# A change to a kernel

A Trainium2 kernel in Tile. Each change is traced through the code before it is run; then its result is given, and at the end why.

## The inputs

From the reference program:

~~~python
D_MODEL = 2048
BATCH = 1
SEQ = 128
DEPTH = 1
DEC_BATCH = 1
DEC_SEQ = 512
PAST_LEN = 128
GRID_W = 64
D_MIX = D_MODEL
D_A = D_MIX // 2
HEAD_A = 64
N_HEADS_A = D_A // HEAD_A
D_B = D_MIX - D_A
N_GROUPS_B = 8
HEAD_B = D_B // N_GROUPS_B
CHUNK = 128
DECAY_LORA = 64
A_LORA = 64
GATE_LORA = 160
C_SHIFT = 3 * D_A + DECAY_LORA + A_LORA + GATE_LORA
P_IN = C_SHIFT + 2 * D_B
D_FF = -(-8 * D_MODEL // (3 * 256)) * 256
RMS_EPS = 1e-6
GN_EPS = HEAD_A * 1e-5
LN_EPS = 1e-5
F32 = jnp.float32
kernel_name = 'hymba_rwkv7_gmlp_flow_step'
_drawn_inputs = setup_inputs
def setup_inputs(seed: int = 0) -> dict:
    key = jax.random.key(seed)
    ks = jax.random.split(key, 32)
    nrm = lambda k, shape, s: jax.random.normal(k, shape, F32) * s
    L = DEPTH
    return {
        'x_prompt': nrm(ks[0], (BATCH, SEQ, D_MODEL), 1.0),
        'x_sample': nrm(ks[1], (DEC_BATCH, DEC_SEQ, D_MODEL), 1.0),
        'state_rwkv': nrm(ks[2], (DEC_BATCH, DEPTH, 2, N_HEADS_A, HEAD_A, HEAD_A), 1.0),
        'c': nrm(ks[3], (DEC_BATCH, D_MODEL), 1.0),
        'c_ctx': nrm(ks[4], (D_MODEL,), 1.0),
        'w_mod': nrm(ks[5], (L, D_MODEL, 6 * D_MODEL), 0.5 * D_MODEL ** -0.5),
        'b_mod': nrm(ks[6], (L, 6 * D_MODEL), 0.02),
        'norm1_g': 1.0 + nrm(ks[7], (L, D_MODEL), 0.05),
        'w_in': nrm(ks[8], (L, D_MODEL, P_IN), D_MODEL ** -0.5),
        'mu_shift': jax.random.uniform(ks[9], (L, 4, C_SHIFT), F32, 0.0, 0.5),
        'w0': jax.random.uniform(ks[10], (L, 2, D_A), F32, -4.0, 1.0),
        'w2': nrm(ks[11], (L, 2, DECAY_LORA, D_A), 0.5 * DECAY_LORA ** -0.5),
        'a0': nrm(ks[12], (L, 2, D_A), 0.5),
        'a2': nrm(ks[13], (L, 2, A_LORA, D_A), 0.5 * A_LORA ** -0.5),
        'g2': nrm(ks[14], (L, GATE_LORA, D_A), GATE_LORA ** -0.5),
        'k_k': 0.85 + nrm(ks[15], (L, D_A), 0.05),
        'k_a': 1.0 + nrm(ks[16], (L, D_A), 0.05),
        'r_k': nrm(ks[17], (L, N_HEADS_A, HEAD_A), 0.1),
        'gn_w': 1.0 + nrm(ks[18], (L, N_HEADS_A, HEAD_A), 0.05),
        'gn_b': nrm(ks[19], (L, N_HEADS_A, HEAD_A), 0.02),
        'gmlp_ln_g': 1.0 + nrm(ks[20], (L, N_GROUPS_B, HEAD_B), 0.05),
        'gmlp_ln_b': nrm(ks[21], (L, N_GROUPS_B, HEAD_B), 0.02),
        'w_spatial': nrm(ks[22], (L, N_GROUPS_B, CHUNK, CHUNK), CHUNK ** -0.5),
        'b_spatial': 1.0 + nrm(ks[23], (L, N_GROUPS_B, CHUNK), 0.05),
        'w_out': nrm(ks[24], (L, D_MIX, D_MODEL), D_MIX ** -0.5),
        'norm2_g': 1.0 + nrm(ks[25], (L, D_MODEL), 0.05),
        'w_ffn_gate': nrm(ks[26], (L, D_MODEL, D_FF), D_MODEL ** -0.5),
        'w_ffn_up': nrm(ks[27], (L, D_MODEL, D_FF), D_MODEL ** -0.5),
        'w_ffn_down': nrm(ks[28], (L, D_FF, D_MODEL), D_FF ** -0.5),
        'final_norm_g': 1.0 + nrm(ks[29], (D_MODEL,), 0.05),
    }
def setup_inputs(seed=0):
    import zlib
    import numpy as np
    out = dict(_drawn_inputs(seed))
    spreads = {}
    factors = {'gn_w': 7.082,
     'gn_b': 21.765,
     'gmlp_ln_g': 7.976,
     'gmlp_ln_b': 31.368,
     'b_spatial': 7.773,
     'norm2_g': 4.023}
    for name, (base, spread) in spreads.items():
        noise = np.random.default_rng([zlib.crc32(name.encode()), seed]).standard_normal(out[name].shape)
        drawn = base * np.exp(spread * noise) if base else spread * noise
        out[name] = __import__('jax').numpy.asarray(drawn.astype(out[name].dtype))
    for name, factor in factors.items():
        out[name] = (out[name] * factor).astype(out[name].dtype)
    return out
~~~

## The kernel

This version passes the check below. Parts that the changes do not touch are left out, as marked.

~~~python
import itertools
import math
from contextlib import ExitStack
import concourse.bass as bass
import concourse.tile as tile
from concourse import mybir
from concourse.masks import make_identity
from concourse._compat import with_exitstack
F32 = mybir.dt.float32
F32R = mybir.dt.float32r
BF16 = mybir.dt.bfloat16
AF = mybir.ActivationFunctionType
# ... lines 13 to 16 left out
P = 128
D = 2048
KB = D // P
T = 640
NT = T // P
HALF = T // 2
CH = 64
NCH = T // CH
# ... lines 25 to 28 left out
DA = 1024
NPAIR = DA // P
# ... lines 31 to 36 left out
LEAD = 2
AMIN = 1.5
ADIV = 12.0
RAW = 4
SMIN = 3.0
GRAN = (1, 3)
SDIV = 9.0
# ... lines 44 to 50 stand in the diff
NREC = 8
CHK = (3, 3, 4, 4, 4, 4)
POOLK = (3,)
LAG = 4
LAST_LAG = 3
ROWO = 4
RAWB = 13
# ... lines 58 to 65 left out
C_MU = 0
# ... lines 67 to 78 left out
F_R, F_G, F_X, F_Z, F_T, REC = 0, 128, 256, 384, 512, 576
class Op:
# ... lines 81 to 83 left out
    def run_of(x):
        n = 1
        for step, count in reversed(list(x.ap)[1 if x.space != DRAM else 0:]):
            if step != n:
# ... lines 88 to 90 left out
    def __init__(self, eng, name, fn, args, kw):
# ... lines 92 to 94 left out
        rest = [x for k, x in [*enumerate(args), *kw.items()] if ap(x) and not any(x is y for y in outs)]
# ... lines 96 to 117 left out
class Kept:
    def __init__(self, pool, bufs=1):
        self.pool, self.bufs, self.past = pool, bufs, {}
    def tile(self, shape, dtype, name, tag=None, bufs=None):
        kw = dict(tag=tag) if tag else {}
        t = self.pool.tile(shape, dtype, name=name, **kw, **({"bufs": bufs} if bufs else {}))
        old = self.past.setdefault(tag or name, [])
        old.append(t.tensor.name)
        if len(old) > (bufs or self.bufs):
            PRED[t.tensor.name] = old[-1 - (bufs or self.bufs)]
        return t
# ... lines 129 to 135 left out
class Ring:
    def __init__(self, pool, tag, bufs):
        self.pool, self.tag, self.bufs, self.live = pool, tag, bufs, []
# ... lines 139 to 142 left out
    def tile(self, shape, dtype, name):
        assert self.free()
        t = self.pool.tile(shape, dtype, tag=self.tag, name=name, bufs=self.bufs)
        self.live.append([t, False])
        return t
    def done(self, t):
        for e in self.live:
            if e[0] is t:
                e[1] = True
class Slots:
# ... lines 153 to 158 left out
    def tile(self, shape, dtype, name):
        tag = self.idle.pop(0)
        t = self.pool.tile(shape, dtype, tag=tag, name=name)
        self.busy[id(t)] = tag, t
        return t
    def done(self, t):
        self.idle.append(self.busy.pop(id(t))[0])
def queue(q):
    while True:
        yield lambda: bool(q)
        yield from q.pop(0)
class Task:
    def __init__(self, gen, prio):
        self.gen, self.prio, self.item, self.over = gen, prio, None, False
        self.step()
    def step(self):
        try:
            self.item = next(self.gen)
            if isinstance(self.item, Op):
                self.item = [self.item]
        except StopIteration:
            self.item, self.over = None, True
    def rank(self):
        return self.prio() if callable(self.prio) else self.prio
class Lister:
    HAND, DRAIN, LAND, RATE = 0.15, 0.2, 1.3, 280e3
    def __init__(self, wide):
        self.clock = dict.fromkeys(("PE", "DVE", "ACT", "POOL", "SP", "DMA"), 0.0)
        self.written, self.used, self.tasks, self.tiling = {}, {}, [], (P, P)
        self.wide = Task(wide, 0)
        self.tasks.append(self.wide)
# ... lines 190 to 209 left out
    def emit(self, task):
        for o in task.item:
# ... lines 212 to 221 left out
            done = end + self.DRAIN * (o.eng == "PE")
            for n in o.writes:
                self.written[n] = (done, by)
            for n in o.reads | o.writes:
                self.used.setdefault(n, {})[by] = done
        task.step()
    def pick(self, eng, tasks):
        now = self.clock[eng]
        c = [(self.ready(t.item), t.rank(), i, t) for i, t in enumerate(tasks)]
        if eng == "PE":
            small = [x for x in c if x[3] is not self.wide and x[0] + SLACK * (x[3].item[0].tiling != self.tiling or self.tiling == (P, P)) <= now]
            wide = [x for x in c if x[3] is self.wide and x[0] <= now]
# ... lines 234 to 239 left out
            if small and (not wide or len(small) >= TOGETHER or now - min(small)[0] >= PATIENCE):
                return now, min(small)[3]
            if wide:
                return now, self.wide
        start = min(max(now, x[0]) for x in c)
        return start, min((x for x in c if max(now, x[0]) <= start), key=lambda x: (x[1], x[0], x[2]))[3]
    def run(self, last=False):
        while not self.wide.over or last:
            for t in self.tasks:
                while callable(t.item) and t.item():
                    t.step()
# ... lines 251 to 254 left out
            if not by:
                assert last
# ... lines 257 to 259 left out
def flow_step(ctx: ExitStack, tc, x_prompt, x_sample, state_rwkv, c, c_ctx, w_mod, b_mod,
# ... lines 261 to 264 left out
    V, S, G, TE = nc.vector, nc.scalar, nc.gpsimd, nc.tensor
# ... lines 266 to 273 left out
    cp = ctx.enter_context(tc.tile_pool(name="const", bufs=1))
    dp = ctx.enter_context(tc.tile_pool(name="dram", bufs=1, space=DRAM))
    cbx = ExitStack()
    cb = cbx.enter_context(tc.tile_pool(name="constb", bufs=1))
# ... lines 278 to 280 left out
    for h in range(2):
        s = slice(CH * h, CH * h + CH)
# ... lines 283 to 286 left out
    V.tensor_tensor_scan(out=mask[:, CH:P], data0=ones16, data1=I2, initial=0.0,
                         op0=ALU.mult, op1=ALU.add)
# ... lines 289 to 295 left out
    def bcast(col, like):
        for _ in like.shape[2:]:
            col = col.unsqueeze(2)
        return col.to_broadcast(list(like.shape))
# ... lines 300 to 302 left out
    modc = {g: cp.tile([P, KB, 2], F32, name=f"modc{g}") for g in (2, 3, 4, 5)}
    cT = cb.tile([P, 2 * KB + 32], F32, name="cT")
    d_o = dp.tile([KB, P, T], F32, name="d_o")
    d_x1 = dp.tile([KB, P, T], F32, name="d_x1")
# ... lines 307 to 313 left out
    st = ctx.enter_context(tc.tile_pool(name="st", bufs=3, side="right"))
    def split(src, nk):
        n = 512 // nk
        raw = st.tile([P, nk, n], F32, tag="raw", name="raw", bufs=3)
        hi = st.tile([P, nk, n], F32R, tag="hi", name="hi")
        lo = st.tile([P, nk, n], F32R, tag="lo", name="lo")
        nc.sync.dma_start(raw, src.rearrange("(k p) n -> p k n", p=P))
        S.copy(hi, raw)
        V.tensor_sub(lo, raw, hi.bitcast(F32))
        return hi, lo
    def mod_cols(pspool, ms, out, tag="pt"):
        pt = pspool.tile([P, 4, P], F32, tag=tag, name="ptm")
        for cb in range(4):
            TE.transpose(pt[:, cb, :], ms[:, cb * P:(cb + 1) * P], ident)
        src = pt.rearrange("p cb (j r) -> p j cb r", r=32)
        for v in range(2):
# ... lines 330 to 345 stand in the diff
                mybir.DependencyClass.NoSync, mybir.DependencyReason.DATA), reason="chain")
    hp = ExitStack()
    hpool = hp.enter_context(tc.tile_pool(name="hpool", bufs=1))
    junk = hpool.tile([P, D], F32, tag="h_hi", name="junk")
    xall = hpool.tile([P, NT, D], F32, tag="h_lo", name="xall")
# ... lines 351 to 357 stand in the diff
        p0b = ph.enter_context(tc.tile_pool(name="p0b", bufs=2))
        wmp = ph.enter_context(tc.tile_pool(name="wmp", bufs=5))
        psx = ExitStack()
        ps0 = psx.enter_context(tc.tile_pool(name="ps0", bufs=6, space=PSUM))
        for t in range(NT):
            nc.sync.dma_start(xall[:, t, :], xrows(t))
# ... lines 364 to 372 left out
        S.activation(th0, crow, AF.Tanh, scale=0.5)
        V.tensor_scalar(th0, th0, 0.5, 0.5, op0=ALU.mult, op1=ALU.add)
        V.tensor_mul(crow, crow, th0)
        pc = ps0.tile([P, 4, P], F32, tag="pt", name="pc")
        TE.transpose(pc[:, 0, 0:32], crow, ident[0:32, 0:32])
        G.memset(cT, 0.0)
        cT3 = cT[:, 0:2 * KB].rearrange("p (k v) -> p k v", v=2)
        V.tensor_copy(cT3[:, :, 0], pc[:, 0, 0:16])
        V.tensor_copy(cT3[:, :, 1], pc[:, 0, 16:32])
        xnT = p0.tile([P, KB, T], F32, name="xnT")
        for t in range(NT):
            xt = xall[:, t, :]
            ss = p0b.tile([P, 1], F32, name="ss")
            S.activation(junk, xt, AF.Square, accum_out=ss)
# ... lines 387 to 390 left out
            for q in range(4):
                pt = ps0.tile([P, 4, P], F32, tag="pt", name="ptx")
                for b in range(4):
                    TE.transpose(pt[:, b, :], xt[:, (4 * q + b) * P:(4 * q + b + 1) * P], ident)
                (S.copy if q % 2 else V.tensor_copy)(xnT[:, 4 * q:4 * q + 4, t * P:(t + 1) * P], pt)
        pp = ps0.tile([P, 4, P], F32, tag="pt", name="pp")
        TE.transpose(pp[:, 0, 0:48], rowC, ident[0:48, 0:48])
        bmod = p0.tile([P, 2, KB], F32, name="bmod")
# ... lines 399 to 422 left out
        def params():
            pp = ptE.tile([P, 4, P], F32, tag="ptE", name="pp")
            TE.transpose(pp[:, 0, :], rowA, ident)
            TE.transpose(pp[:, 1, :], rowB, ident)
            V.tensor_copy(prm[:, 0:nA], pp[:, 0, 0:nA])
            V.tensor_copy(prm[:, nA:C_N1], pp[:, 1, 0:C_N1 - nA])
            V.tensor_copy(prm[:, C_N2:NPRM], pp[:, 1, C_N2 - nA:NPRM - nA])
        psx.close()
# ... lines 431 to 437 stand in the diff
            pm = pm_.tile([P, 512], F32, tag="pmod", name=f"pm{g}")
            V.memset(pm, 0.0)
            for q in range(4):
                wt = wmp.tile([P, 4, 512], F32, tag="wmod", name="wt")
                nc.sync.dma_start(wt, w_mod[0, 512 * q:512 * q + 512, g * D + 512 * j:g * D + 512 * j + 512]
                                  .rearrange("(i p) n -> p i n", p=P))
                for i in range(4):
                    k = 2 * (4 * q + i)
                    TE.matmul(pm[32 * i:32 * i + 2, :], cT[:, k:k + 2], wt[:, i, :],
# ... lines 447 to 449 left out
            S.copy(ms, pm)
            yield
            pt = ptE.tile([P, 4, P], F32, tag="ptE", name="ptm")
            for cb in range(4):
                TE.transpose(pt[:, cb, :], ms[:, cb * P:(cb + 1) * P], ident)
            m = mc[:, g, 4 * j:4 * j + 4, :]
            V.tensor_reduce(out=m, in_=pt.rearrange("p cb (i r) -> p cb r i", r=32)[:, :, 0:2, :],
                            axis=AX.X, op=ALU.add)
            V.tensor_tensor(out=m, in0=m, in1=bc(bmod[:, g, 4 * j:4 * j + 4]), op=ALU.add)
# ... lines 459 to 473 stand in the diff
            for kb in range(4 * j, 4 * j + 4):
                hf = p0b.tile([P, T], F32, name="hf")
                for (lo, hi, v) in SEG:
                    V.tensor_scalar(hf[:, lo:hi], xnT[:, kb, lo:hi], mc[:, 1, kb, v:v + 1],
                                    mc[:, 0, kb, v:v + 1], op0=ALU.mult, op1=ALU.add)
                S.copy(h_hi[:, kb, :], hf)
                V.tensor_sub(h_lo[:, kb, :], hf, h_hi[:, kb, :].bitcast(F32))
            prods = products(j)
            if j == 1:
                rows()
            if j == 2:
                params()
# ... lines 486 to 492 stand in the diff
    osl = lambda h: slice(64 * (1 - h), 64 * (1 - h) + 64)
    lo32 = lambda h: slice(64 * (1 - h), 64 * (1 - h) + 32)
    hi32 = lambda h: slice(64 * (1 - h) + 32, 64 * (1 - h) + 64)
    scan1 = bk.tile([P, HALF], BF16, name="scan1", bufs=1)
    V.memset(scan1, 1.0)
    V.memset(scan1.rearrange("p (c t) -> p c t", t=CH)[:, :, 0:1], 0.0)
    waM = bk.tile([P, 2, T], F32R, name="waM", bufs=1)
    c0l = bk.tile([P, 27], F32, name="c0l", bufs=1)
    c0c = bk.tile([P, 27], F32, name="c0c", bufs=1)
    def mucol(m, b):
        col = C_MU + 24 * m + b if b < 24 else (C_MU2 + 2 * m + b - 24 if b < 26 else C_MU3 + m)
        return prm[:, col:col + 1]
    for (dst, a, n) in ((slice(0, 24), C_MU, 24), (slice(24, 26), C_MU2, 2), (slice(26, 27), C_MU3, 1)):
        V.tensor_add(c0c[:, dst], prm[:, a:a + n], prm[:, a + n:a + 2 * n])
        V.tensor_add(c0l[:, dst], prm[:, a + 2 * n:a + 3 * n], prm[:, a + 3 * n:a + 4 * n])
# ... lines 508 to 510 left out
    w0h = bk.tile([P, 32], F32, name="w0h", bufs=1)
    V.tensor_scalar_mul(w0h, prm[:, C_W0:C_W0 + 32], 0.5)
    kah = bk.tile([P, 8], F32, name="kah", bufs=1)
    V.tensor_scalar_mul(kah, prm[:, C_KA:C_KA + 8], 0.5)
    ka1 = bk.tile([P, 8], F32, name="ka1", bufs=1)
# ... lines 516 to 519 left out
    class Mixer:
        def __init__(self):
            self.q, self.left, self.budget, self.done, self.apart = [], 0.0, 0.0, 0, False
# ... lines 523 to 526 left out
        def run(self, budget, many=True):
            if self.apart and not many or wide[0] < self.hold:
# ... lines 529 to 531 left out
            while self.budget > 0 and self.q:
                try:
                    c = next(self.q[0])
                    if isinstance(c, int):
                        self.hold, self.budget = wide[0] + c, 0.0
# ... lines 537 to 542 left out
                except StopIteration:
                    self.q.pop(0)
                    self.done += 1
# ... lines 546 to 550 left out
                self.run(1e9)
            self.left = self.budget = 0.0
        def finish(self, i):
            self.until(lambda: self.done > i)
        def until(self, ready):
            while self.q and not ready():
# ... lines 557 to 563 stand in the diff
            yield oS.activation(dst[:, lo:hi], pr[:, lo:hi], AF.Copy, scale=(c0c if v else c0l)[:n, b:b + 1])
        def add(o, i, m):
            return oV.scalar_tensor_tensor(out=o, in0=i, scalar=mucol(m, b)[:n, :], in1=o, op0=ALU.mult, op1=ALU.add)
        d3, q3 = v3(dst), v3(pr)
        yield add(d3[:, :, 1:CH], q3[:, :, 0:CH - 1], 0)
        yield add(d3[:, :, 0:CH - 1], q3[:, :, 1:CH], 1)
        yield add(dst[:, 576:577], pr[:, 575:576], 0)
        yield add(dst[:, 575:576], pr[:, 576:577], 1)
        yield add(dst[:, CH:LAT], pr[:, 0:LAT - CH], 2)
        yield add(dst[:, 0:LAT - CH], pr[:, CH:LAT], 3)
    def low_rank(pr, b, n):
        z = bk.tile([P, T], F32, tag="zr", name="zl", bufs=2)
        yield from shifted(z, pr, b, n)
# ... lines 577 to 588 left out
    def head_sums(src, evac):
        for hf in range(2):
            s = slice(HALF * hf, HALF * hf + HALF)
# ... lines 592 to 595 left out
            slots.done(ps)
    def turned(src, dst, name):
        for (t0, t1) in ((0, 4), (4, 5)):
# ... lines 599 to 601 left out
            yield oS.copy(dst[:, t0:t1, :], ps[:, 0:t1 - t0, :])
            slots.done(ps)
    class Pair:
        pass
    pairs = [Pair() for _ in range(NPAIR)]
    def take_r(pr, p, read):
        o = pairs[p]
        zr = bk.tile([P, T], F32, tag="zr", name="zr", bufs=2)
        yield from shifted(zr, pr, p)
        o.zr = zr
    def take_v(pr, p, read):
        o = pairs[p]
        yield lambda: done["zv"] == p
        o.zv = bk.tile([P, T], F32, tag="zv", name="zv", bufs=1)
        yield from shifted(o.zv, pr, 16 + p)
        read()
        vt = bp.tile([P, NT, P], F32, tag="vt", name="vt", bufs=1)
        yield from turned(o.zv, vt, "pvt")
        yield oQ.dma_start(d_vt[p, 0].rearrange("(q t) v -> t q v", t=P), vt)
        yield oQ.dma_start(c3(d_vt[p, 1]), c3(d_vt[p, 0])[:, ::-1])
    def take_k(pr, p, read):
        o = pairs[p]
        o.GB, o.dd = {}, {}
        zk = bk.tile([P, T], F32, tag="zk", name="zk")
        yield from shifted(zk, pr, 8 + p)
        read()
        nkk = bk.tile([P, T], F32, tag="nkk", name="nkk", bufs=1)
        yield oV.tensor_scalar_mul(nkk, zk, prm[:, C_KK + p:C_KK + p + 1])
        sq = bk.tile([P, T], F32, tag="t1", name="sqk", bufs=2)
# ... lines 631 to 634 left out
        rk = gs.tile([P, NT, 2], F32, name="rk")
        yield oV.tensor_scalar_max(rk, pn, 1e-24)
        slots.done(pn)
        yield oG.tensor_tensor(out=rk, in0=rk, in1=bcast(mhalf, rk), op=ALU.pow)
        rb = bp.tile([P, NT, 2, CH], F32, tag="t2", name="rb", bufs=1)
        yield oS.copy(rb, rk.unsqueeze(3).to_broadcast([P, NT, 2, CH]))
        for (c0, c1) in ((0, 4), (4, 5)):
# ... lines 642 to 644 left out
            s = slice(c0 * P, c1 * P)
            yield oV.scalar_tensor_tensor(out=nkk[:, s], in0=nkk[:, s], scalar=-1.0,
                                         in1=ps[:, 0:c1 - c0, :].rearrange("p t c -> p (t c)"), op0=ALU.mult, op1=ALU.mult)
            slots.done(ps)
        fs = bk.tile([P, T], F32, tag="fs", name="fs", bufs=1)
        for d in range(2):
            rev = (lambda ap: ap[:, :, ::-1]) if d else (lambda ap: ap)
            last = 0 if d else CH - 1
            sg = bk.tile([P, T], F32, tag="t1", name="sg", bufs=2)
            tha = bp.tile([P, T], F32, tag="t3", name="tha", bufs=1)
            for hf in range(2):
                s = slice(HALF * hf, HALF * hf + HALF)
                for h, dst in enumerate((sg, tha)):
# ... lines 658 to 660 left out
                    yield [oT.matmul(ps, w[:, h, :], waM[:, h, s], start=i == 0, stop=i == 1) for i, w in enumerate(wl[p, d])]
                    c = 16 * h + 8 * d + p
                    yield oS.activation(dst[:, s], ps, AF.Tanh, scale=0.5, bias=w0h[:, c:c + 1])
                    slots.done(ps)
            del wl[p, d]
            yield oS.activation(sg, sg, AF.Copy, scale=0.5, bias=0.5)
            L = bp.tile([P, T], F32, tag="t2", name="L", bufs=1)
            for lo in (0, HALF):
                s = slice(lo, lo + HALF)
                o_, i_ = (L[:, s][:, ::-1], sg[:, s][:, ::-1]) if d else (L[:, s], sg[:, s])
                yield oV.tensor_tensor_scan(out=o_, data0=scan1, data1=i_, initial=0.0, op0=ALU.mult, op1=ALU.add)
            gam = bk.tile([P, T], F32, tag="t1", name="gam", bufs=2)
# ... lines 673 to 677 left out
            yield lambda: gone["R"] == n
            R = bz.tile([P, NCH, 2, CH], F32, tag="R", name="R")
            ra = rev(R[:, :, 0, :])
# ... lines 681 to 686 left out
            f = fs if d == 0 else bk.tile([P, T], F32, tag="t1", name="f", bufs=2)
            yield oS.activation(f, tha, AF.Identity, scale=kah[:, p:p + 1], bias=ka1[:, p:p + 1])
            zr = o.zr
            yield oV.tensor_mul(rev(R[:, :, 1, :]), v3(zr), g3)
            yield oQ.dma_start(d_S[p, :, d, :, F_R:F_R + P], R.rearrange("p c s t -> p c (s t)"))
            yield oV.scalar_tensor_tensor(out=tha, in0=tha, scalar=1.0, in1=nkk, op0=ALU.add, op1=ALU.mult)
            yield oV.tensor_mul(f, f, zk)
            yield lambda: gone["X"] == n
            X = bz.tile([P, NCH, 2, CH], F32, tag="X", name="X", bufs=1)
            yield oV.scalar_tensor_tensor(out=rev(X[:, :, 1, :]), in0=v3(tha), scalar=-0.5, in1=i3, op0=ALU.mult, op1=ALU.mult)
            yield oV.tensor_mul(rev(X[:, :, 0, :]), v3(f), i3)
            qT.append(tail(p, d, R, X))
            if d:
                yield oV.tensor_add(fs, fs, f)
        yield oV.scalar_tensor_tensor(out=fs, in0=fs, scalar=prm[:, C_RK + p:C_RK + p + 1], in1=zr,
                                     op0=ALU.mult, op1=ALU.mult)
        zv = o.zv
        bv = bp.tile([P, T], F32, tag="t3", name="bv", bufs=1)
        yield from head_sums(fs, lambda ps, s: oV.tensor_mul(bv[:, s], ps, zv[:, s]))
        done["zv"] += 1
        yield oQ.dma_start(d_bv[p], bv)
    wl, done = {}, {"zv": 0}
    def low_weights():
        for n in range(2 * NPAIR):
            p, d = divmod(n, 2)
            raw = bk.tile([P, 2, P], F32, tag="wlr", name="wlr", bufs=1)
            for h, w in enumerate((w2, a2)):
                yield oQ.dma_start(raw[:, h, :], w[0, d, :, p * P:(p + 1) * P].unsqueeze(0).to_broadcast([2, 64, P]))
            yield lambda: not wl
            wh, lo = (bk.tile([P, 2, P], F32R, tag=n, name=n, bufs=1) for n in ("wh", "wl"))
# ... lines 717 to 719 left out
    gone = {"R": 0, "X": 0, "A": 0}
    def tail(p, d, R, X):
# ... lines 722 to 751 left out
    def turned_x(p, d, X):
        for (c0, c1) in ((0, 4), (4, 8), (8, NCH)):
# ... lines 754 to 760 left out
            dst = d_S[p, :, d, c0:c1, F_X:F_X + P]
# ... lines 762 to 765 left out
    def first_z(p, d, GA):
        Z = bz.tile([P, NCH, 2, CH], F32, tag="Z", name="Z")
# ... lines 768 to 770 left out
        for c0 in (0, 5):
# ... lines 772 to 777 left out
            for h in range(2):
                yield oS.copy(Z[osl(h), c0:c0 + 5, h, :], ps[osl(h)])
            slots.done(ps)
        yield oQ.dma_start(d_S[p, :, d, :, F_Z:F_Z + P], Z.rearrange("p c h v -> p c (h v)"))
    def gelu2(xx):
        sq = bp.tile([P, T], F32, tag="u2", name="gq", bufs=1)
        yield oS.activation(sq, xx, AF.Square)
        yield oV.tensor_scalar(sq, sq, GC1, 1.0, op0=ALU.mult, op1=ALU.add)
        yield oV.tensor_mul(sq, sq, xx)
        yield oS.activation(sq, sq, AF.Tanh, scale=GC0)
        yield oV.scalar_tensor_tensor(out=xx, in0=sq, scalar=1.0, in1=xx, op0=ALU.add, op1=ALU.mult)
    vts = [None] * 8
    def take_gv(vv, g, read):
        lng, lnb, wsp = (gs.tile([P, P], F32, tag=n, name=n) for n in ("lng", "lnb", "wsp"))
# ... lines 792 to 794 left out
        yield from gelu2(vv)
# ... lines 796 to 798 left out
        wspT = gs.tile([P, P], F32, name="wspT")
        yield oS.copy(wspT, pw[:, 0, :])
        slots.done(pw)
        vt = bp.tile([P, NT, P], F32, tag="vt2", name="vt2", bufs=1)
        yield from turned(vv, vt, "pvt2")
        bc = lambda ap: ap.unsqueeze(2).to_broadcast([P, NT, P])
        mn = gs.tile([P, NT], F32, name="gmn")
        yield oV.tensor_reduce(out=mn, in_=vt, axis=AX.X, op=ALU.add)
        yield oV.tensor_scalar_mul(mn, mn, 1.0 / P)
        yield oV.tensor_tensor(out=vt, in0=vt, in1=bc(mn), op=ALU.subtract)
        sq = bp.tile([P, NT, P], F32, tag="u2", name="gsq", bufs=1)
        yield oS.activation(sq, vt, AF.Square)
        va = gs.tile([P, NT], F32, name="gva")
        yield oV.tensor_reduce(out=va, in_=sq, axis=AX.X, op=ALU.add)
        yield oV.tensor_scalar(va, va, 1.0 / P, 4.0 * LN_EPS, op0=ALU.mult, op1=ALU.add)
        rstd = gs.tile([P, NT], F32, name="grs")
        yield oG.tensor_tensor(out=rstd, in0=va, in1=bcast(mhalf, va), op=ALU.pow)
        yield oV.tensor_tensor(out=vt, in0=vt, in1=bc(rstd), op=ALU.mult)
        fb = lambda ap: ap.unsqueeze(1).to_broadcast([P, NT, P])
        yield oV.tensor_tensor(out=vt, in0=vt, in1=fb(lng), op=ALU.mult)
        yield oV.tensor_tensor(out=vt, in0=vt, in1=fb(lnb), op=ALU.add)
        vts[g] = (vt, wspT)
    def take_gu(uu, g, read):
        bsp = gs.tile([P, P], F32, tag="wsp", name="bsp")
        yield oQ.dma_start(bsp, b_spatial[0, g].partition_broadcast(P))
        yield from gelu2(uu)
        vt, wspT = vts[g]
        sp = bp.tile([P, NT, P], F32, tag="u2", name="sp", bufs=1)
        for (t0, t1) in ((0, 4), (4, 5)):
# ... lines 828 to 832 left out
            slots.done(ps)
        yield oV.scalar_tensor_tensor(out=uu, in0=uu, scalar=0.5, in1=sp.rearrange("p t n -> p (t n)"),
                                     op0=ALU.mult, op1=ALU.mult)
        yield oQ.dma_start(d_o[8 + g], uu)
    A1_ = bp.tile([P, 2, NCH, 32], F32, name="A1_")
    TB = bp.tile([P, 2, NCH, 2, 32], F32, name="TB")
    mx2 = bk.tile([80, 2, 2, 16, 16], F32, name="mx2", bufs=1)
    mx3 = bk.tile([80, 2, 64], F32, name="mx3", bufs=1)
    gi = bk.tile([80, 2, 16, 16], F32, name="gi", bufs=1)
# ... lines 842 to 844 left out
    def solve(p):
# ... lines 846 to 862 left out
        d2 = db.tile([8, 2, NCH, 2, 16, 16], F32, tag="d2", name="d2")
# ... lines 864 to 866 left out
    def merge(p, d2):
# ... lines 868 to 877 left out
        for d in range(2):
            GBd = GB[d]
            TF = bp.tile([P, NCH, CH], F32, tag="TF", name="TF")
# ... lines 881 to 883 left out
            def blk(lhs, rhs, rows=range(4)):
                ps = slots.tile([P, NCH, 32], F32, "pblk")
                four = []
                for cc in range(NCH):
                    for a_ in rows:
                        s = slice(32 * a_, 32 * a_ + 32)
# ... lines 890 to 892 left out
            M1 = bp.tile([P, NCH, 32], F32, tag="M1", name="M1")
# ... lines 894 to 897 left out
            slots.done(ps)
# ... lines 899 to 903 left out
            slots.done(ps)
# ... lines 905 to 910 left out
            slots.done(ps)
            M2 = bp.tile([P, NCH, 32], F32, tag="M1", name="M2")
# ... lines 913 to 919 left out
            slots.done(ps)
# ... lines 921 to 927 left out
            slots.done(ps)
            yield oG.dma_start(d_S[p, :, d, :, F_T:F_T + CH], TF)
            merged.append(p)
        yield oG.memset(TB[:, :, :, 0, 0:16], 0.0)
    def mod_all():
        n = 0
# ... lines 934 to 940 stand in the diff
                yield [oT.matmul(pm[32 * j:32 * j + 2, :], cT[:, 2 * kb:2 * kb + 2], quad[:, j, :],
                                start=(kb == 0), stop=(kb == KB - 1), tile_position=(0, 32 * j)) for j in range(4)]
            ms = bk.tile([P, 4, 512], F32, tag="mraw", name=f"ms{g}", bufs=1)[:, 0, :]
            yield oG.memset(ms, 0.0)
            for j in range(4):
                for v in range(2):
# ... lines 947 to 956 left out
            slots.done(pt)
    qA, qB, qS, qM, qT, qR, qX, qZ = [], [], [], [], [], [], [], []
    blocks = [(FIRST[i], lambda h, read, i=i, n=n: low_rank(h, 24 + i, n), qA) for i, n in enumerate((P, P, 32))]
    def block(col, fn, i, q):
        blocks.append((col, lambda pr, read: fn(pr, i, read), q))
    g = 0
    for p in range(NPAIR):
        block(P * p, take_r, p, qR)
        block(2 * DA + P * p, take_v, p, qR)
        block(DA + P * p, take_k, p, qA)
        while g < GORD[p]:
            block(CSH + DA + P * g, take_gv, g, qB)
            block(CSH + P * g, take_gu, g, qB)
            g += 1
    pieces = [(b, q) for b in range(len(blocks)) for q in range(4)]
    N0 = 4 * len(FIRST)
    parts, praw = {}, []
    def take(b, halves):
        yield prw.free
        pr = prw.tile([P, T], F32, "praw")
        for hf in range(2):
            yield oS.copy(pr[:, HALF * hf:HALF * hf + HALF], halves[hf])
            big.done(halves[hf])
        def task():
            yield from blocks[b][1](pr, lambda: prw.done(pr))
            prw.done(pr)
        blocks[b][2].append(task())
    def fetch():
        for n in range(N0, len(pieces)):
            b, q = pieces[n]
            yield rwr.free
            raw = rwr.tile([P, 4, P], F32, "raw")
            yield oQ.dma_start(raw, w_in[0, q * 512:(q + 1) * 512, blocks[b][0]:blocks[b][0] + P].rearrange("(k p) n -> p k n", p=P))
            praw.append(raw)
    def parted():
        for n in range(N0, len(pieces)):
            yield lambda: praw
            raw = praw.pop(0)
            yield hir.free
            hi = hir.tile([P, 4, P], F32R, "hi")
            yield oS.copy(hi, raw)
            yield lor.free
            lo = lor.tile([P, 4, P], F32R, "lo")
            yield oV.tensor_sub(lo, raw, hi.bitcast(F32))
            rwr.done(raw)
            parts[n] = hi, lo
    def wides():
        for n in range(N0, len(pieces)):
# ... lines 1005 to 1007 left out
            if q == 0:
                halves = []
            for hf in range(2):
                if q == 0:
                    yield big.free
                    halves.append(big.tile([P, HALF], F32, "big"))
                s = slice(HALF * hf, HALF * hf + HALF)
                for k in range(4):
                    kb = 4 * q + k
                    yield [oT.matmul(halves[hf], hi[:, k, :], h_hi[:, kb, s], start=(kb == 0), stop=False),
                           oT.matmul(halves[hf], hi[:, k, :], h_lo[:, kb, s], start=False, stop=False),
                           oT.matmul(halves[hf], lo[:, k, :], h_hi[:, kb, s], start=False, stop=(kb == KB - 1))]
                    wide[0] += 1
            hir.done(hi)
            lor.done(lo)
            if q == 3:
                qE.append(take(b, halves))
# ... lines 1025 to 1038 stand in the diff
    big, slots = Ring(Kept(pb), "big", 3), Slots(Kept(pk), "g", 4)
    with tc.manual_schedule(engines={getattr(mybir.EngineType, e) for e in ("PE", "DVE", "Activation", "Pool", "SP")}):
        plan = Lister(wides())
        plan.add(queue(qE), 0)
        plan.add(fetch(), 1)
        plan.add(parted(), lambda: 1 if len(parts) < 1 else 6)
        plan.add(queue(qA), 2)
        plan.add(low_weights(), 2)
        plan.add(queue(qR), 2)
        plan.add(queue(qT), 2)
        plan.add(queue(qX), 2)
        plan.add(queue(qZ), 2)
        plan.add(queue(qM), 3)
        plan.add(queue(qS), 4)
        plan.add(queue(qB), 5)
        plan.add(mod_all(), 5)
        plan.run()
# ... lines 1056 to 1061 stand in the diff
    xau, xal = (xax.enter_context(tc.tile_pool(name=n, bufs=1, side="right")) for n in ("xau", "xal"))
    class xap:
        @staticmethod
        def tile(shape, dtype, tag, name):
            pool = xau if tag in UPPER else xal
            return pool.tile(shape, dtype, tag=tag, name=name)
    UPPER = [f"x1_{m}" for m in range(6)] + ["rs2"]
    x1T = [xap.tile([P, T], F32, tag=f"x1_{m}", name="x1T") for m in reversed(range(KB))][::-1]
    rsp = xap
    xep = xex.enter_context(tc.tile_pool(name="xep", bufs=1, side="right"))
    obp = [obx.enter_context(tc.tile_pool(name=n, bufs=1, side="right")) for n in ("oba", "obb")]
    pbig = obx.enter_context(tc.tile_pool(name="pbig", bufs=2, space=PSUM))
    o_hi, o_lo = {}, {}
    def o_load(kb):
        o_hi[kb], o_lo[kb] = (obp[kb % 8 // 4].tile([P, T], F32R, tag=f"{n}{kb % 8}", name=n) for n in ("oh", "ol"))
        raw = o_lo[kb].bitcast(F32)
        nc.sync.dma_start(raw, d_o[kb])
        S.copy(o_hi[kb], raw)
        V.tensor_sub(o_lo[kb], raw, o_hi[kb].bitcast(F32))
    def wout(m, q):
        halves = [pbig.tile([P, HALF], F32, tag="big", name="big") for _ in range(2)]
        r0 = (8 + 4 * q) * P
        hi, lo = split(w_out[0, r0:r0 + 4 * P, m * P:(m + 1) * P], 4)
        for hf in range(2):
            s = slice(HALF * hf, HALF * hf + HALF)
            for k in range(4):
                kb = 8 + 4 * q + k
                TE.matmul(halves[hf], hi[:, k, :], o_hi[kb][:, s], start=(k == 0), stop=False)
                TE.matmul(halves[hf], hi[:, k, :], o_lo[kb][:, s], start=False, stop=False)
                TE.matmul(halves[hf], lo[:, k, :], o_hi[kb][:, s], start=False, stop=(k == 3))
                yield 0.4
            add_out(m, halves, hf)
    def add_out(m, halves, hf=None):
        for (lo, hi, v) in ((0, HALF, 0), (HALF, LAT, 0), (LAT, T, 1)):
            if hf is not None and lo // HALF != hf:
                continue
            dst = x1T[m][:, lo:hi]
            o = HALF * (lo // HALF)
            V.scalar_tensor_tensor(out=dst, in0=halves[lo // HALF][:, lo - o:hi - o], scalar=modc[2][:, m, v:v + 1],
                                   in1=dst, op0=ALU.mult, op1=ALU.add)
    with ExitStack() as ph:
        rw = ph.enter_context(tc.tile_pool(name="rw", bufs=1))
        sm = ph.enter_context(tc.tile_pool(name="sm", bufs=2))
        pws = ph.enter_context(tc.tile_pool(name="pws", bufs=2, space=PSUM))
        pu = ph.enter_context(tc.tile_pool(name="pu", bufs=1, space=PSUM))
        po = ph.enter_context(tc.tile_pool(name="po", bufs=1, space=PSUM))
        py = ph.enter_context(tc.tile_pool(name="py", bufs=1, space=PSUM))
# ... lines 1109 to 1112 left out
        S.copy(gh, gl.bitcast(F32))
# ... lines 1114 to 1117 left out
        S.copy(gq, gr)
        for k in (1, 3):
            s = slice(32 * k, 32 * k + 32)
# ... lines 1121 to 1123 left out
        U = [Set() for _ in range(NPAIR)]
        def flip(cc):
            a, b = cc[0], NCH + cc[1]
            return slice(a, b + 1, b - a)
        seqs = {False: list(zip(LATC, LATC[::-1])), True: list(zip(CTXC, CTXC[::-1]))}
        recs, todo = {}, []
        for p in range(NPAIR):
            for step in range(len(LATC)):
                for ctx_ in (False, True):
                    if step < len(seqs[ctx_]):
                        todo.append((OFF * p + 1 + 3 * step, p, ctx_, step))
        todo.sort()
        def load_next():
            if todo:
                _, p, ctx_, step = todo.pop(0)
                r = rw.tile([P, 2, REC], F32, tag="rec", name="rec", bufs=NREC)
                nc.sync.dma_start(r, d_S[p].rearrange("p d c f -> p (d c) f")[:, flip(seqs[ctx_][step])])
                recs[p, ctx_, step] = r
# ... lines 1142 to 1144 left out
        def swap(src):
            ps = pws.tile([P, 2, CH], F32, tag="ws", name="swap")
            for d in range(2):
                for h in range(2):
                    TE.matmul(ps[hsl(h), d, :], src[hsl(h), d, :], I2[hsl(h), :], start=True, stop=True)
# ... lines 1150 to 1152 left out
        def recur(p):
# ... lines 1154 to 1161 left out
            def outputs():
# ... lines 1163 to 1165 left out
                def states(e, r, ST, **kw):
                    for d in range(2):
                        for h in range(2):
                            TE.matmul(ys[d][hsl(h), e, :], r[hsl(h), d, F_R + CH:F_R + P], ST[hsl(h), d, :], **kw)
                def chunk(e, r, **kw):
                    for d in range(2):
                        for h in range(2):
                            TE.matmul(ys[d][hsl(h), e, :], r[:, d, F_G + CH * h:F_G + CH * h + CH],
                                      r[:, d, F_Z + CH * h:F_Z + CH * h + CH], **kw)
                for e, (cc, r, ST) in enumerate(late):
# ... lines 1176 to 1183 left out
                for e, (cc, r, ST) in enumerate(late):
                    for d in range(2):
                        S.activation(u.Y[:, d, cc[d], :], ys[d][:, e, :], AF.Copy, accum_out=u.ys[:, d, cc[d]:cc[d] + 1])
                    load_next()
                late.clear()
            for step in range(len(LATC)):
                act = [c for c in chains if step < len(seqs[c[0]])]
                Ws = []
                for ctx_, ST in act:
                    r = recs[p, ctx_, step]
# ... lines 1194 to 1197 left out
                    for d in range(2):
                        for h in range(2):
                            TE.matmul(w_ps[osl(h), d, :], r[hsl(h), d, F_R:F_R + CH], ST[hsl(h), d, :],
# ... lines 1201 to 1208 left out
                for (ctx_, ST), W in zip(act, Ws):
                    r = recs[p, ctx_, step]
                    ups = pu.tile([P, 2, CH], F32, tag="u", name="u_ps")
                    for d in range(2):
                        for h in range(2):
                            q = osl(h)
                            TE.matmul(ups[q, d, :], r[q, d, F_T:F_T + CH],
# ... lines 1216 to 1218 left out
                    S.copy(r[64:128, :, F_Z:F_Z + CH], ups[64:128])
# ... lines 1220 to 1248 left out
        def finish(p):
# ... lines 1250 to 1274 left out
            for (a, b) in hv:
# ... lines 1276 to 1282 left out
                dst = v3(bv)[:, a:b, :]
# ... lines 1284 to 1323 left out
        for _ in range(4):
# ... lines 1325 to 1330 left out
        for _ in range(NREC - 4):
# ... lines 1332 to 1347 left out
        for kb in range(6):
            o_load(kb)
        m2.drain()
        for kb in (6, 7):
            o_load(kb)
    xcx, xdx = ExitStack(), ExitStack()
    X = {}
    t1, t2 = slice(0, HALF), slice(HALF, T)
    PORD = (1, 2, 3, 7, 5, 6, 4)
# ... lines 1357 to 1369 left out
        X[i, j] = x
    rs = rsp.tile([P, T], F32, tag="rs2", name="rs2")
    def first_half(j):
        for kb in (j, j + 8):
# ... lines 1374 to 1383 left out
        for n, q, _ in PLAIN:
            for w, k0 in ((w_ffn_gate, 0), (w_ffn_gate, 8), (w_ffn_up, 0), (w_ffn_up, 8)):
                pool, bufs = (gus[0], RAWB) if gus else (st, 3)
                raw = pool.tile([P, 4, P], F32, tag="raw", name="raw", bufs=bufs)
# ... lines 1388 to 1393 left out
    def parts(raw, nk=4):
        pool, kw = (gus[-1], dict(bufs=1)) if gus and next(turn4) == 3 else (st, {})
        hi = pool.tile([P, 4, P], F32R, tag="hi", name="hi", **kw)
        lo = pool.tile([P, 4, P], F32R, tag="lo", name="lo", **kw)
# ... lines 1398 to 1407 left out
        V.tensor_tensor(out=modc[4], in0=modc[4],
                        in1=prm[:, C_N2:C_N2 + KB].unsqueeze(2).to_broadcast([P, KB, 2]), op=ALU.mult)
# ... lines 1410 to 1421 left out
                raw = st.tile([P, 4, P], F32, tag="raw", name="raw", bufs=3)
# ... lines 1423 to 1425 left out
                hi = pool.tile([P, 4, P], F32R, tag="hi", name="hi", **kw)
                lo = pool.tile([P, 4, P], F32R, tag="lo", name="lo", **kw)
# ... lines 1428 to 1432 left out
        for hf in range(2):
# ... lines 1434 to 1436 left out
                ps = pool.tile([P, HALF], F32, tag="big", name="big")
# ... lines 1438 to 1457 left out
        for _ in range(2):
# ... lines 1459 to 1469 left out
        for kb, i in ((j, 5), (j + 8, 4)):
# ... lines 1471 to 1486 left out
    pP = ctx.enter_context(tc.tile_pool(name="pP", bufs=8, space=PSUM))
# ... lines 1488 to 1507 left out
                        CP[n, u, h] = pP.tile([P, 512], F32, tag="P", name="C")[:, 0:HALF]
# ... lines 1509 to 1516 left out
    def plain_out(n, h):
        if h == 0:
            acts.append(xap.tile([P, T], F32, tag=f"x1_{6 + n}", name="act"))
        pa, dst = tmp("pa"), acts[n][:, (t1, t2)[h]]
# ... lines 1521 to 1553 left out
        return pP.tile([P, 512], F32, tag="P", name=f"P{i}")[:, 0:HALF], False
    ahead = []
    def seven(b11, b12, b21, b22, x, hook, nk=4, bank=fresh, last=True, then=()):
        def combine(out, a, b):
            combined(out, a, b, nk)
        t3 = [st.tile([P, 4, P], F32, tag="raw", name="t3", bufs=3) for _ in b11]
# ... lines 1560 to 1568 left out
        for o, i in enumerate(PORD):
            ps, filled = bank(i)
            nq = len(b11)
            for q in range(nq):
# ... lines 1573 to 1575 left out
                elif then:
                    step = then.pop(0)
# ... lines 1578 to 1652 left out
                    raw = gu.tile([P, 4, P], F32, tag="raw", name="raw", bufs=RAWB)
# ... lines 1654 to 1658 left out
    for _ in range(9):
# ... lines 1660 to 1742 left out
    for _ in range(2):
# ... lines 1744 to 1752 left out
    slot = lambda n, i: acc[:, n, (i - 1) * HALF:i * HALF]
    def seg(h):
        return ((0, HALF, 0),) if h == 0 else ((0, LAT - HALF, 0), (LAT - HALF, HALF, 1))
    class Sum:
# ... lines 1757 to 1760 left out
        def __call__(self, o, p):
            dst = slot(self.n, PORD[o])
# ... lines 1763 to 1774 left out
    class Last:
# ... lines 1776 to 1810 left out
        def rows(self):
            n, cs = self.n, self.cs
            for q0 in (0, 2, 4):
                nt = min(2, NT - q0)
                pr = pP.tile([P, 2, 256], F32, tag="P", name="prd")
# ... lines 1816 to 1835 left out
    held = {}
# ... lines 1837 to 1839 left out
        final, turn, after = c == NC - 1, s % 8 == 7 and c < NC - 1, s % 8 == 0 and c > 0
# ... lines 1841 to 1874 left out
    for _, work in later:
# ... lines 1876 to 1880 left out
    V.tensor_reduce(out=rs, in_=sse, axis=AX.X, op=ALU.add)
# ... lines 1882 to 1899 left out
def kernel(**inputs):
# ... lines 1901 to 1907 left out
    for name in _INS:
        a = _np.ascontiguousarray(inputs[name])
        arrays[f"in_{name}_dram"] = a
        args.append(nc.dram_tensor(f"in_{name}_dram", a.shape, _mybir.dt.from_np(a.dtype), kind="ExternalInput").ap())
    for i, (shape, dtype) in enumerate(_OUTS):
        dt = _mybir.dt.from_np(_np.dtype(dtype))
        args.append(nc.dram_tensor(f"out_{i}_dram", shape, dt, kind="ExternalOutput").ap())
# ... lines 1915 to 1919 left out
~~~

## The check

Each version is built for the chip and then run in the instruction-level simulator with its race detector on. The run must end, and the outputs must be finite and agree with the reference within bounds. A version can fail by a data race, a semaphore race, a deadlock, NaN or inf, wrong values, a read of memory that it has not written, or a refusal by the build. The simulator fills memory that was never written with NaN and refuses most reads of bytes that still belong to an earlier tile. Tile gives a tile its slot at its first write; tiles of one tag take their slots in the order in which the code first writes them, while other ready work may be reordered; a deadlock over slots is found when the kernel is built.

## Change 1, to the kernel above

~~~diff
--- before.py
+++ after.py
@@ -44,7 +44,7 @@
 HOLD = 68
 WAIT = 20
 SUBST = 4.6
-MODR = 19.0
+MODR = 18.0
 TOGETHER = 2
 PATIENCE = 2.0
 SLACK = 1.0
@@ -330,16 +330,14 @@
             V.tensor_copy(out.rearrange("p (j cb) v -> p j cb v", cb=4)[:, :, :, v],
                           src[:, :, :, v])
     wide = [0]
-    def win(halves, q, hi, lo, hfs=(0, 1), step=lambda k: None):
-        for hf in hfs:
-            s = slice(HALF * hf, HALF * hf + HALF)
-            for k in range(4):
-                kb = 4 * q + k
-                TE.matmul(halves[hf], hi[:, k, :], h_hi[:, kb, s], start=(kb == 0), stop=False)
-                TE.matmul(halves[hf], hi[:, k, :], h_lo[:, kb, s], start=False, stop=False)
-                TE.matmul(halves[hf], lo[:, k, :], h_hi[:, kb, s], start=False, stop=(kb == KB - 1))
-                wide[0] += 1
-                step(k)
+    def win(ps, q, hi, lo, hf, start, stop):
+        s = slice(HALF * hf, HALF * hf + HALF)
+        for k in range(4):
+            kb = 4 * q + k
+            TE.matmul(ps, hi[:, k, :], h_hi[:, kb, s], start=start and k == 0, stop=False)
+            TE.matmul(ps, hi[:, k, :], h_lo[:, kb, s], start=False, stop=False)
+            TE.matmul(ps, lo[:, k, :], h_hi[:, kb, s], start=False, stop=stop and k == 3)
+            wide[0] += 1
     def chain(made):
         for a, b in zip(made, made[1:]):
             tc.add_manual_dep(b.ins, a.ins.name, mybir.DependencyInfo(
@@ -351,7 +349,11 @@
     pmx, pex, pbx = ExitStack(), ExitStack(), ExitStack()
     pm_ = pmx.enter_context(tc.tile_pool(name="pm_", bufs=1, space=PSUM))
     ptE = pex.enter_context(tc.tile_pool(name="ptE", bufs=1, space=PSUM))
-    FIRST = (3072, 3200, 3328)
+    FIRST = (3072, 3200, 3328, 0, 2 * DA, DA)
+    KEEP = (1, 4)
+    bzx = ExitStack()
+    bz = Kept(bzx.enter_context(tc.tile_pool(name="bz", bufs=1, side="right")))
+    early = [bz.tile([P, 2, T], F32, tag=t, name="early")[:, i, :] for t in ("R", "X", "Z") for i in range(2)]
     with ExitStack() as ph:
         ph.enter_context(tc.manual_schedule(engines={mybir.EngineType.PE}))
         p0 = ph.enter_context(tc.tile_pool(name="p0", bufs=1))
@@ -431,7 +433,7 @@
         h_hi = hpool.tile([P, KB, T], F32R, tag="h_hi", name="h_hi")
         h_lo = hpool.tile([P, KB, T], F32R, tag="h_lo", name="h_lo")
         pe = pex.enter_context(tc.tile_pool(name="pe", bufs=6, space=PSUM))
-        early = [[pe.tile([P, HALF], F32, tag="big", name="big") for _ in range(2)] for _ in FIRST]
+        kept = {b: [pe.tile([P, HALF], F32, tag="kept", name="kept", bufs=4) for _ in range(2)] for b in KEEP}
         mc = p0.tile([P, 2, KB, 2], F32, name="mc")
         bc = lambda ap: ap.unsqueeze(2).to_broadcast([P, 4, 2])
         def quarter(g, j):
@@ -459,15 +461,26 @@
             if g == 1:
                 V.tensor_tensor(out=m, in0=m, in1=bc(prm[:, C_N1 + 4 * j:C_N1 + 4 * j + 4]), op=ALU.mult)
         def products(j):
-            for col, halves in zip(FIRST, early):
+            for b, col in enumerate(FIRST):
                 hi, lo = split(w_in[0, j * 512:(j + 1) * 512, col:col + P], 4)
                 for hf in range(2):
-                    win(halves, j, hi, lo, (hf,))
+                    dst = early[b][:, HALF * hf:HALF * hf + HALF]
+                    if b in KEEP:
+                        win(kept[b][hf], j, hi, lo, hf, j == 0, j == 3)
+                        if j == 3:
+                            S.copy(dst, kept[b][hf])
+                    else:
+                        ps = pe.tile([P, HALF], F32, tag="big", name="big", bufs=2)
+                        win(ps, j, hi, lo, hf, True, True)
+                        if j == 0:
+                            S.copy(dst, ps)
+                        else:
+                            V.tensor_add(dst, ps, dst)
                     yield
         prods = iter(())
         for j in range(4):
             for i, _ in enumerate(itertools.chain(quarter(1, j), quarter(0, j))):
-                if i in (2, 3, 4, 6, 7, 8):
+                if i in (2, 3, 4, 6, 7, 8, 9):
                     next(prods, None)
             for _ in prods:
                 pass
@@ -486,7 +499,7 @@
         for _ in prods:
             pass
     v3 = lambda ap: ap.rearrange("p (c t) -> p c t", t=CH)
-    bk, bp, gs, bz = (hp.enter_context(tc.tile_pool(name=n, bufs=1)) for n in ("bk", "bp", "gs", "bz"))
+    bk, bp, gs = (hp.enter_context(tc.tile_pool(name=n, bufs=1)) for n in ("bk", "bp", "gs"))
     db = hp.enter_context(tc.tile_pool(name="db", bufs=2, space=DRAM))
     BQ = nc.gpsimd
     hsl = lambda h: slice(64 * h, 64 * h + 64)
@@ -557,7 +570,7 @@
                 self.hold, self.budget = 0, 0.0
                 self.run(0.01)
     oV, oS, oG, oT, oQ = (Deferred(*x) for x in (("DVE", V), ("ACT", S), ("POOL", G), ("PE", TE), ("SP", nc.sync)))
-    bk, bp, gs, bz, db = Kept(bk), Kept(bp), Kept(gs), Kept(bz), Kept(db, 2)
+    bk, bp, gs, db = Kept(bk), Kept(bp), Kept(gs), Kept(db, 2)
     def shifted(dst, pr, b, n=P):
         dst, pr = dst[:n, :], pr[:n, :]
         for (lo, hi, v) in SEG:
@@ -934,7 +947,7 @@
         for g in (2, 4, 3, 5):
             pm = pm_.tile([P, 512], F32, tag="pmod", name=f"pm{g}")
             for kb in range(KB):
-                yield lambda: wide[0] >= 96 + MODR * n
+                yield lambda: wide[0] >= 192 + MODR * n
                 n += 1
                 quad = bk.tile([P, 4, 512], F32, tag="mraw", name="wt", bufs=1)
                 yield oQ.dma_start(quad.rearrange("p j n -> p (j n)"), w_mod[0, kb * P:(kb + 1) * P, g * D:(g + 1) * D])
@@ -1025,14 +1038,9 @@
     qE = []
     prw = Ring(bp, "praw", RAW)
     rwr, hir, lor = (Ring(Kept(st, 3), n, 3) for n in ("raw", "hi", "lo"))
-    for b, halves in enumerate(early):
-        pr = prw.tile([P, T], F32, "praw")
-        for hf in range(2):
-            S.copy(pr[:, HALF * hf:HALF * hf + HALF], halves[hf])
-        def task(b=b, pr=pr):
-            yield from blocks[b][1](pr, lambda: prw.done(pr))
-            prw.done(pr)
-        qA.append(task())
+    for b, pr in enumerate(early):
+        assert blocks[b][0] == FIRST[b]
+        blocks[b][2].append(blocks[b][1](pr, lambda: None))
     pex.close()
     pb = pbx.enter_context(tc.tile_pool(name="pb", bufs=3, space=PSUM))
     pk = pbx.enter_context(tc.tile_pool(name="pk", bufs=1, space=PSUM))
@@ -1056,6 +1064,7 @@
     plan.run(last=True)
     assert not (qT or qA or qB or qS or qM or qE or qR or qX or qZ) and len(merged) == 2 * NPAIR
     hp.close()
+    bzx.close()
     pbx.close()
     pmx.close()
     xax, xex, obx = ExitStack(), ExitStack(), ExitStack()
~~~

### Trace

1. Diff inventory.
 - `MODR` 19.0 to 18.0: pacing of `mod_all`.
 - `win` takes one PSUM tile, one `hf`, and `start`/`stop`.
 - `FIRST` grows to six columns. `KEEP = (1, 4)`. Pool `bz` moves to the right side, opened before phase `ph`, wrapped in `Kept`. `early` becomes six SBUF views under tags R, X, Z.
 - PSUM pool `pe`: tag `kept` (bufs 4) and tag `big` (bufs 2).
 - `products`: kept blocks are copied at j == 3, the others evacuated every j by copy or add. The index tuple gains 9.
 - `bz` leaves the later pool line and the later `Kept` line.
 - `mod_all` gate 96 becomes 192.
 - The setup of `qA` from PSUM becomes a loop queueing six tasks on the `early` views.
 - `bzx.close()` is added after `hp.close()`.

2. Pacing. Six blocks, four j, two halves, four k give 6·4·8 = 192 increments of `wide[0]`, so the gate's base matches. Blocks total 3 + 24 + 16 = 43, so `wide[0]` ends at 43·32 = 1376. The last gate is 192 + 18·63 = 1326, below 1376, so the gate opens. At 19.0 it would be 1389 and would not, so the constant follows from the new base.

3. Block order. `blocks` holds three low-rank entries, then for p = 0 `take_r` at column 0, `take_v` at 2·DA = 2048, `take_k` at DA = 1024. `FIRST` ends `0, 2 * DA, DA`. The assertion `blocks[b][0] == FIRST[b]` holds for b = 0..5. `N0 = 4 * len(FIRST)` = 24, so `fetch`, `parted` and `wides` start at block 6. Each stored function takes `(pr, read)`, and `lambda: None` serves as `read`.

4. PSUM banks in phase `ph`. `psx.close()` comes before `pe`. Then `pm_` 1 + `ptE` 1 + `kept` 4 + `big` 2 = 8 banks, each [P, HALF] tile being 1280 bytes and padded to one bank. That is exactly the eight the Trainium skill gives per partition.

5. Accumulation flags in `win`. For a kept block j = 0 passes `start=True`, which reaches only k = 0; j = 3 passes `stop=True`, which reaches only k = 3. Each kept tile has its own bank, so no second group's start clears its bits. For a non-kept block every j is a whole group with start and stop. By the PSUM page the first matmul of a group must clear the bits, and it does. `V.tensor_add(dst, ps, dst)` has one PSUM input and one SBUF input, within VectorE's limit of one PSUM tensor input. The sums of four partial fp32 groups are the same products in another order.

6. The storage of `early`. The line is `early = [bz.tile([P, 2, T], F32, tag=t, name="early")[:, i, :] for t in ("R", "X", "Z") for i in range(2)]`. Is one tile made per tag with two views, or one tile per view? The element expression contains the `bz.tile(...)` call, and a comprehension evaluates it for every (t, i). Run by hand: (R,0) call 1, (R,1) call 2, (X,0) call 3, (X,1) call 4, (Z,0) call 5, (Z,1) call 6. Six tiles result, each 2·640·4 = 5120 bytes, of which only half is used.

7. How many slots do those six have? The pool is opened with `bufs=1` and `Kept.tile` passes no `bufs`. So each tag has one slot, for two tiles. `Kept` itself records it: on the second R call `len(old)` is 2 > 1, so `PRED` names the first R tile as the predecessor of the second. Owners: early[0] and early[1] share the R slot, early[2] and early[3] the X slot, early[4] and early[5] the Z slot.

8. When does each take its slot? A slot is given at the first write, and freed once every accessor of the earlier tile is done. First trip, j = 0, in block order:
 - b = 0: `S.copy(dst, ps)` into early[0] for hf 0 and 1. It takes the R slot.
 - b = 1: in `KEEP`, no SBUF write until j = 3.
 - b = 2: `S.copy` into early[2]. It takes the X slot.
 - b = 3: `S.copy` into early[3], a different tile of tag X. It needs the slot that early[2] holds.

9. Can early[2] be released at that point? Its accessors include `V.tensor_add(dst, ps, dst)` at j = 1, 2, 3 and the reads in `low_rank` of block 2 in the main phase. All are needed before its release. So the copy into early[3] at j = 0 must wait for the j = 1 products of block 2.

10. Can the scheduler reach those by running other work first? PE is manually scheduled in `ph`: `tc.manual_schedule(engines={mybir.EngineType.PE})`, so its instructions keep the written order. Block 3's matmuls take the two `big` slots after block 2's two tiles are evacuated. Those two PSUM tiles are read only by the copies into early[3], which wait. Block 4 is kept and writes its `kept` tiles without needing a `big` slot. Block 5, hf 0, then asks for a third `big` tile and finds both held. PE stops there at j = 0. The matmuls for block 2 at j = 1 come later in the same PE order.

11. The cycle is closed: copy into early[3] waits for release of early[2]; that waits for the j = 1 add; that waits for its PE matmuls; those follow block 5's j = 0 matmuls; those wait for a `big` slot; that slot is held until the copy into early[3]. No engine choice breaks it, since every edge is a data dependence, a slot or the PE order. The remaining question is whether different halves `[:, 0, :]` and `[:, 1, :]` avoid the clash. They do not: slots are granted to whole tiles, and these are different tiles on one slot.

12. Remaining tags. R: early[1] is first written at j = 3 by `S.copy(dst, kept[b][hf])`, and waits for early[0]'s readers in `low_rank`, after the phase. Z: early[5], first written at j = 0, comes in code before early[4], first written at j = 3. There early[4] waits for the reads of early[5] in `take_k`. On Z this would add a second cycle: `take_k` is gated in the list by later work, while `done["zv"]` and `take_v` need early[4]; its inner lines are partly left out, and the verdict does not need it.

13. Other places. `bz` on the right side sits after `st` and is closed before `xau` opens, so the stack order holds. `take_k` later requests tag R with [P, NCH, 2, CH], also 5120 bytes, so the tag's size is unchanged. The `ph` space total cannot be formed from printed lines. The added index 9 only calls `next(prods, None)` once more per j; the loop `for _ in prods: pass` drains the rest.

14. Weighing. The slot cycle on tag X arises at the first j, on every schedule, and is met while the kernel is built, before any value or race can be examined. The arithmetic, banks, gates and block order checked above all close. The forecast is a deadlock over slots found at build time; a refusal for lack of space would have to come from sizes that are not printed.

Verdict before the run: it deadlocks (chance of passing: 4 in 100).

### Result

The version deadlocked.

~~~text
DeadlockException: Deadlock detected!
Tile pm0_812 (needed by I-813, InstMemset from kernel.py::441) is waiting for a slot of tag 'pmod' of pool 'pm_' (bufs=1); all of that tag's slots are held by pm1_724.
Tile early_116 (needed by I-598, InstTensorCopy from kernel.py::476) is waiting for a slot of tag 'X' of pool 'bz' (bufs=1); all of that tag's slots are held by early_115.
Tile big_656 (needed by I-657, InstMatmult from kernel.py::337) is waiting for a slot of tag 'big' (without tag= or offset=, a tile's tag is its name) of pool 'pe' (bufs=2); all of that tag's slots are held by big_585, big_606.
Tile wt_820 (needed by I-821, InstDMACopy from kernel.py::444) is waiting for a slot of tag 'wmod' of pool 'wmp' (bufs=5); all of that tag's slots are held by wt_726, wt_732, wt_738, wt_764, wt_814.
Tile raw_957 (needed by I-960, InstDMACopy from kernel.py::320) is waiting for a slot of tag 'raw' (without tag= or offset=, a tile's tag is its name) of pool 'st' (bufs=3); all of that tag's slots are held by raw_844, raw_886, raw_927.
Tile hi_845 (needed by I-848, InstTensorCopy from kernel.py::321) is waiting for a slot of tag 'hi' (without tag= or offset=, a tile's tag is its name) of pool 'st' (bufs=3); all of that tag's slots are held by hi_651, hi_745, hi_787.
If the tiles on a line above must be live at the same time, raise bufs= for their tag or give some of them another tag.
  line 1924, in kernel: with _tile.TileContext(nc) as tc:
~~~

## Trying a fix

Steps 6 to 11 found it: early_116, needed by I-598, is the second X tile, behind early_115 in a one-slot tag. big_656 waits on big_585 and big_606, the uncopied sums of step 10. One tile per tag with two views is required; R and Z have the same slip.

~~~diff
--- before.py
+++ after.py
@@ -354,5 +354,6 @@
     bzx = ExitStack()
     bz = Kept(bzx.enter_context(tc.tile_pool(name="bz", bufs=1, side="right")))
-    early = [bz.tile([P, 2, T], F32, tag=t, name="early")[:, i, :] for t in ("R", "X", "Z") for i in range(2)]
+    early2 = [bz.tile([P, 2, T], F32, tag=t, name="early") for t in ("R", "X", "Z")]
+    early = [e[:, i, :] for e in early2 for i in range(2)]
     with ExitStack() as ph:
         ph.enter_context(tc.manual_schedule(engines={mybir.EngineType.PE}))
~~~

Three tiles on three one-slot tags hold all six blocks, so no early copy waits for a slot and PE goes on past block 5. Tag sizes stay at 5120 bytes, 15360 in all. The take_k R and X tiles now wait for both views; printed order has take_r read its view before X is written. Left are the unprinted space total with bz beside phase ph, and the order of the first Z write after take_v, likely in place. Chance of passing: 82 in 100.

The patched version deadlocked.

~~~text
DeadlockException: Deadlock detected!
Tile zr_1798 (needed by I-1799, InstActivation from kernel.py::93) is waiting for a slot of tag 'zr' (without tag= or offset=, a tile's tag is its name) of pool 'bk' (bufs=2); all of that tag's slots are held by zl_1718, zr_1561.
Tile raw_1847 (needed by I-1855, InstDMACopy from kernel.py::93) is waiting for a slot of tag 'raw' (without tag= or offset=, a tile's tag is its name) of pool 'st' (bufs=3); all of that tag's slots are held by raw_1716, raw_1737, raw_1815.
If the tiles on a line above must be live at the same time, raise bufs= for their tag or give some of them another tag.
  line 1925, in kernel: with _tile.TileContext(nc) as tc:
~~~

### A second try, on top of the first

The run shows the first fault gone: no early or big tile is named, and another now shows. Names and code order give the holders. zr_1561 is take_r's tile for pair 0, kept until take_k for pair 0 reads it; zl_1718 belongs to a low_rank task. zr_1798 is then pair 1's. Tag zr has bufs=2. The change queues take_r and take_v for pair 0 on qR at once, beside three low_rank tasks and take_k on qA, so block 6, likely pair 1's take_r, can start before low_rank ends. Its shifted activation is listed on ACT before later ACT work, likely low_rank's last, on which zl_1718 depends; raw_1847 likely waits behind it. Pair 1 has to wait until qA reaches take_k, which sets GB. Gating pair 0 too could leave take_k without o.zr.

~~~diff
--- before.py
+++ after.py
@@ -621,4 +621,5 @@
     def take_r(pr, p, read):
         o = pairs[p]
+        yield lambda: p == 0 or hasattr(pairs[0], "GB")
         zr = bk.tile([P, T], F32, tag="zr", name="zr", bufs=2)
         yield from shifted(zr, pr, p)
~~~

Once take_k for pair 0 starts, every low_rank operation is listed, so its zl slot can free without pair 1, and zr_1561 plus pair 1's tile fit two slots. Pair 2 stays behind take_v for pair 1, gated by done. No space is added. The low_rank tasks need nothing from qR in print, so the gate should open. Left-out lines may hide another order that the earlier queueing upsets, such as a Z or tail tile. Chance of passing: 73 in 100.

The patched version passed the check.

The run confirms the two patches together; the patched version was not run on a chip. The gate was not run without the first hunk. It cures the slot fault and gives up the overlap of pair 1's shift with the low-rank tasks. The tries guessed at `low_rank`'s tail, whose lines are left out, and at block 6, which depends on the left-out `GORD`. The first try calls one tile per tag "required"; as the message says, more slots or a tag for each tile would also clear that wait, at the cost of space. Another place to mend: `zr = o.zr` in `take_k` has no printed gate on `take_r`.

## Why change 1 failed

The deciding rule is Tile's: a slot goes to a whole tile and is free only after all accessors of the earlier tile. Before the change the first blocks' sums stayed in PSUM tiles of their own, each with a slot, until the phase ended, so no block's sum waited for another block's sum to leave an SBUF slot.

The second fault falls under the same rule, inside a fixed order. In the main part the engines run in the order of the list, and the message shows that `Lister`, whose `ready` is left out, did not hold this task back for want of a slot. A task may therefore write a new tile only where a slot is free, or where the last use of a tile whose slot it can take does not itself wait, through an engine's order or a dependence, for that write. With `bufs=2` for `zr`, pair 0's tile and one low-rank tile fill the tag, and pair 1's needs a third slot until the low-rank tasks are listed.

Before the change pair 0's `take_r` came only with the wide products of its block, while the low-rank tasks were queued from the start. Pair 1's `take_r` also had three more blocks of the main part before it. That order, and the printed gate `yield prw.free` in `take`, kept the tiles apart.

On a chip. The build stops while the instructions are being ordered, so no program exists and nothing reaches a chip.

The trace in hindsight. Steps 6 to 11 decided the first deadlock, and the message confirms its slot waits. The j = 1 add and the PE order come from the code. Recounted: 192 increments, 43 blocks, 1376, 1326, 1389, eight banks and 5120 bytes all hold.

The trace did not follow which queue each of the six tasks joins, nor how many `zr` tiles are then live. That was the second fault, and it shows only once the first is gone.

One weak place is step 12: "`take_k` is gated in the list by later work". The printed `take_k` runs `shifted(zk, pr, 8 + p)` before its printed gates, so its reads of `early[5]` come first. A second cycle on Z is not shown. In the patched version each of R, X and Z has one early tile, so that sharing is gone.

To carry over. When a change carves several long-lived views out of a one-slot tag, count how often the `tile()` call itself runs: inside a comprehension over the views it makes one tile per view, and the second waits for every accessor of the first. When it also queues tasks earlier, count the tiles of each shared tag that can then be live at once.
